# A change to a kernel

A Trainium2 kernel in Tile for eight cores. Each change is traced through the code before it is run; then its result is given, and at the end why.

## The inputs

From the reference program:

~~~python
D_MODEL = 1024
BATCH = 1
SEQ = 2048
DEPTH = 1
HEAD_DIM = 64
DIFF_HEADS = 4
DIFF_V_DIM = 2 * HEAD_DIM
SWA_Q_HEADS = 8
SWA_KV_HEADS = 2
SWA_GROUP = SWA_Q_HEADS // SWA_KV_HEADS
WINDOW = 128
Q_BLOCK = 128
ROPE_THETA = 10000.0
N_GROUPS = 4
EXPERTS_PER_GROUP = 8
N_EXPERTS = N_GROUPS * EXPERTS_PER_GROUP
TOP_K_IN_GROUP = 2
EXPERT_FF = 512
EXPERT_BLOCK = 256
EPS = 1e-6
NEG = -1e30
DIFF_QK_COLS = DIFF_HEADS * 2 * HEAD_DIM
DIFF_V_COLS = DIFF_HEADS * DIFF_V_DIM
SWA_Q_COLS = SWA_Q_HEADS * HEAD_DIM
SWA_KV_COLS = SWA_KV_HEADS * HEAD_DIM
IN_COLS = 2 * DIFF_QK_COLS + DIFF_V_COLS + SWA_Q_COLS + 2 * SWA_KV_COLS
MIX_WIDTH = DIFF_V_COLS + SWA_Q_COLS
SPLITS = [DIFF_QK_COLS, 2 * DIFF_QK_COLS, 2 * DIFF_QK_COLS + DIFF_V_COLS,
          2 * DIFF_QK_COLS + DIFF_V_COLS + SWA_Q_COLS,
          2 * DIFF_QK_COLS + DIFF_V_COLS + SWA_Q_COLS + SWA_KV_COLS]
kernel_name = "hymba_diffattn_swasink_hiermoe"
_drawn_inputs = setup_float32
def setup_float32(seed: int = 0) -> dict:
    key = jax.random.key(0)
    ks = jax.random.split(key, 20)
    f32 = jnp.float32
    L, D = DEPTH, D_MODEL
    nrm = lambda k, shape, s: jax.random.normal(k, shape, f32) * s
    return {
        "x": nrm(ks[0], (BATCH, SEQ, D), 1.0),
        "norm1_g": 1.0 + nrm(ks[1], (L, D), 0.05),
        "w_in": nrm(ks[2], (L, D, IN_COLS), D ** -0.5),
        "lambda_q1": nrm(ks[3], (L, HEAD_DIM), 0.1),
        "lambda_k1": nrm(ks[4], (L, HEAD_DIM), 0.1),
        "lambda_q2": nrm(ks[5], (L, HEAD_DIM), 0.1),
        "lambda_k2": nrm(ks[6], (L, HEAD_DIM), 0.1),
        "subln_g": 1.0 + nrm(ks[7], (L, DIFF_V_DIM), 0.05),
        "sinks": nrm(ks[8], (L, SWA_Q_HEADS), 0.5),
        "w_out": nrm(ks[9], (L, MIX_WIDTH, D), MIX_WIDTH ** -0.5),
        "norm2_g": 1.0 + nrm(ks[10], (L, D), 0.05),
        "w_router_group": nrm(ks[11], (L, D, N_GROUPS), D ** -0.5),
        "b_router_group": nrm(ks[12], (L, N_GROUPS), 0.01),
        "w_router_expert": nrm(ks[13], (L, D, N_EXPERTS), D ** -0.5),
        "b_router_expert": nrm(ks[14], (L, N_EXPERTS), 0.01),
        "w_gate": nrm(ks[15], (L, N_EXPERTS, D, EXPERT_FF), D ** -0.5),
        "w_up": nrm(ks[16], (L, N_EXPERTS, D, EXPERT_FF), D ** -0.5),
        "w_down": nrm(ks[17], (L, N_EXPERTS, EXPERT_FF, D), EXPERT_FF ** -0.5),
        "final_g": 1.0 + nrm(ks[18], (D,), 0.05),
    }
def setup_float32(seed=0):
    import zlib
    import numpy as np
    out = dict(_drawn_inputs(seed))
    spreads = {}
    factors = {'lambda_q2': 200.0,
     'sinks': 25.583,
     'b_router_group': 3.837,
     'b_router_expert': 3.902,
     'lambda_q1': 2.896}
    for name, (base, spread) in spreads.items():
        noise = np.random.default_rng([zlib.crc32(name.encode()), seed]).standard_normal(out[name].shape)
        drawn = base * np.exp(spread * noise) if base else spread * noise
        out[name] = __import__('jax').numpy.asarray(drawn.astype(out[name].dtype))
    for name, factor in factors.items():
        out[name] = (out[name] * factor).astype(out[name].dtype)
    return out
def setup_inputs():
    return {k: jnp.asarray(v).astype(jnp.bfloat16) for k, v in setup_float32(0).items()}
~~~

## The kernel

This version passes the check below. Parts that the changes do not touch are left out, as marked.

~~~python
import math
import ml_dtypes
import numpy as np
import concourse.bass as bass
from concourse import mybir
from concourse.replica_groups import get_cc_xor_peer_info
BF = mybir.dt.bfloat16
F32 = mybir.dt.float32
U32 = mybir.dt.uint32
I32 = mybir.dt.int32
ACT = mybir.ActivationFunctionType
ALU = mybir.AluOpType
AX = mybir.AxisListType
ENG = mybir.EngineType
G = [list(range(8))]
EPS = 1e-6
C = 32
N = 192
QK_LIMIT = 400.0
SINK_LIMIT = 60.0
PAIR_OF_ONES = float(np.array([0x3F803F80], np.uint32).view(np.float32)[0])
LAMBDA_INIT = 0.8 - 0.6 * math.exp(-0.3 * 0)
def input_shard_spec():
    a = ("core_a", "core_b", "hbm")
    return {"x": (None, a, None), "sinks": (None, a)}
def rope_tables():
    inv = (1.0 / (np.float32(10000.0) ** (np.arange(0, 64, 2, dtype=np.float32) / np.float32(64)))).astype(np.float32)
    ang = np.arange(2048, dtype=np.float32)[:, None] * inv[None, :]
    c, s = np.cos(ang).T, np.sin(ang).T
    t = np.stack([np.tile(c, (4, 1)), np.tile(s, (4, 1))], 1).astype(np.float32)
    return np.ascontiguousarray(t.reshape(128, 2, 8, 256).transpose(2, 0, 1, 3))
def const_table():
# ... lines 33 to 44 left out
    iot = np.tile(np.arange(1, C + 1, dtype=np.float32), (128, 1))
# ... lines 46 to 49 left out
def kernel(tc, ins, outs):
# ... lines 51 to 54 left out
    NCF = ct.shape[1]
# ... lines 56 to 58 left out
    mdram = nc.inline_tensor(np.tile((np.arange(8)[None, :] < np.arange(8)[:, None]).astype(np.float32)[:, None, :], (1, 128, 1)), name="before")
    idram = nc.inline_tensor(np.tile(np.concatenate([e32, e32 // 8])[None], (128, 1)).astype(np.float32), name="iotas")
    placed = []
    with tc.sbuf_pool(name="main", bufs=1) as pp:
        def A(name, shape, dt, p0, p1):
            n = 1
            for v in shape[1:]:
                n *= v
            n = -(-(n * mybir.dt.size(dt)) // 32) * 32
            o = 0
            busy = sorted((a, b) for a, b, q0, q1 in placed if q0 <= p1 and p0 <= q1)
            for a, b in busy:
                if o + n <= a:
                    break
                o = max(o, b)
            placed.append((o, o + n, p0, p1))
            return pp.tile(shape, dt, name=name, offset=o)
# ... lines 76 to 89 left out
        onesm = cb[:, 640:768]
        iotj = cb[:, 768:768 + C]
# ... lines 92 to 97 left out
        def load_in(lo, hi):
            nc.sync.dma_start(out=win[:, :, lo:hi], in_=w_in[:, :, lo:hi])
# ... lines 100 to 103 left out
        before = A("before", [128, 8], F32, 0, 9)
# ... lines 105 to 114 left out
        g2 = A("g2", [128, 8], BF, 0, 9)
# ... lines 116 to 118 left out
        with nc.allow_non_contiguous_dma(reason="small"):
# ... lines 120 to 122 left out
            nc.sync.dma_start(out=sub[:], in_=ins["subln_g"][0].rearrange("(p o) -> p o", o=1))
            nc.sync.dma_start(out=g2[:], in_=ins["norm2_g"][0].rearrange("(k p) -> p k", p=128))
            nc.sync.dma_start(out=wr[:, :, 0:4], in_=ins["w_router_group"][0].rearrange("(k p) n -> p k n", p=128))
            nc.sync.dma_start(out=wr[:, :, 8:40], in_=ins["w_router_expert"][0].rearrange("(k p) n -> p k n", p=128))
            nc.sync.dma_start(out=brb[:, 0:4], in_=ins["b_router_group"][0:1, :].to_broadcast([128, 4]))
            nc.sync.dma_start(out=brb[:, 8:40], in_=ins["b_router_expert"][0:1, :].to_broadcast([128, 32]))
            nc.sync.dma_start(out=iotas[:], in_=idram[:])
            nc.sync.dma_start(out=before[:], in_=mdram[bass.ds(pid, 1)].rearrange("o p s -> p (o s)"))
            nc.sync.dma_start(out=gf[:], in_=ins["final_g"].rearrange("(o d) -> o d", o=1).to_broadcast([128, 1024]))
        zer = A("zer", [128, 512], BF, 0, 4)
        nc.vector.memset(zer[:].bitcast(F32), 0.0)
# ... lines 134 to 137 left out
        def rstd_of(dst, ss, n, width):
            t = small.tile([128, 8], F32, name="rs_t")
            nc.vector.tensor_scalar(t[:, 0:width], ss, 1.0 / n, EPS, ALU.mult, ALU.add)
            return nc.gpsimd.tensor_tensor(dst, t[:, 0:width], mhalf[:, 0:width], ALU.pow)
        wloads = []
        wo = ins["w_out"][0].rearrange("(k p) n -> p k n", p=128)
# ... lines 144 to 152 left out
        def sync_after(x, first):
            tc.add_manual_dep(x.ins, first.ins.name, mybir.DependencyInfo(mybir.DependencyClass.Sync, mybir.DependencyReason.DATA), reason="order")
        def behind(x, first):
            tc.add_manual_dep(x.ins, first.ins.name, mybir.DependencyInfo(mybir.DependencyClass.NoSync, mybir.DependencyReason.SCHED_ONLY), reason="order")
        def busy(n, dst, first):
            for _ in range(n):
                w = nc.tensor.matmul(dst, zer[:, 0:128], zer[:], start=True, stop=True)
                if first is not None:
                    sync_after(w, first)
        def after(d, first):
            tc.add_manual_dep(d.ins, first.ins.name, mybir.DependencyInfo(mybir.DependencyClass.Sync, mybir.DependencyReason.DATA), reason="gate")
        def load_w(n, first):
            for _ in range(n):
                if wloads:
                    t, src = wloads.pop(0)
                    after(nc.sync.dma_start(out=t, in_=src), first)
        def exchange(pairs, pat="R p S f -> S p R f"):
            with tc.collective(replica_groups=G, shared_outs=[o for o, _ in pairs], sems=len(pairs)) as cc:
                incs = []
                for (o, i), s in zip(pairs, cc.sems):
                    incs.append(cc.remote_dma_broadcast_einops(o, i, remote_sem=s, rearrange=pat))
                for (o, i), s, n in zip(pairs, cc.sems, incs):
                    cc.wait_inc(s, n, acquire=[o])
        with tc.sbuf_pool(name="small", bufs=2) as small, tc.sbuf_pool(name="junkp", bufs=1) as junkp:
            warm = small.tile([128, 1], F32, name="warm")
# ... lines 178 to 183 left out
            vs = A("vs", [128, 8, 2, 194], BF, 0, 0)
            nc.gpsimd.memset(vs[:, :, :, 128:129], 1.0)
            nc.gpsimd.memset(vs[:, :, :, 193:194], 1.0)
            ss = small.tile([128, 2], F32, name="ss")
            for b in range(2):
                jk = junkp.tile([128, 1024], BF, name="junk")
# ... lines 190 to 192 left out
            for t in (k_all, q_all, sk_all, sq_all):
                for lo in (64, 96):
                    one = lo == 64 and t in (k_all, sk_all)
                    nc.gpsimd.memset(t[lo:lo + 32].rearrange("p r t -> p (r t)").bitcast(F32), PAIR_OF_ONES if one else 0.0)
            rr1 = A("rr1", [128, 2], F32, 0, 1)
            nc.vector.tensor_tensor(rr1[:], rs1[:], rs1[:], ALU.mult)
# ... lines 199 to 209 left out
            def bound_local(nsq, n, extra):
                okt = small.tile([128, 34], F32, name="okt")
                h = n // 2
                for b in range(2):
                    nc.vector.tensor_scalar(okt[:, h * b:h * b + h], nsq[:, b, :], rr1[:, b:b + 1], QK_LIMIT, ALU.mult, ALU.is_le)
                for lim, op in extra:
                    nc.vector.tensor_scalar(okt[:, n:n + 1], snf[:], lim, None, op)
                    n += 1
                okf = small.tile([128, 1], F32, name="okf")
                nc.vector.tensor_reduce(okf[:], okt[:, 0:n], AX.X, ALU.min)
                return okf
            def bound_sum(i, dst, okf):
                m = nc.tensor.matmul(dst, onef[:], okf[:], start=True, stop=True)
                nc.vector.tensor_scalar(okx[i][:].rearrange("p r o -> p (r o)"), dst.to_broadcast([128, 16]), 127.5, None, ALU.is_ge)
                return m
            def bound_all(i):
                okm = small.tile([1, 4], F32, name="okm")
                nc.gpsimd.tensor_tensor(okm[:], oka[i][0:1, 0:4, 0], oka[i][0:1, 4:8, 0], ALU.mult)
                nc.gpsimd.tensor_tensor(okm[:, 0:2], okm[:, 0:2], okm[:, 2:4], ALU.mult)
                nc.gpsimd.tensor_tensor(okm[:, 0:1], okm[:, 0:1], okm[:, 1:2], ALU.mult)
                return nc.gpsimd.tensor_copy(oki[i][:], okm[:, 0:1])
            qf = q_all[:].rearrange("p r t -> p (r t)")
            kf = k_all[:].rearrange("p r t -> p (r t)")
            def shift_diff(psT):
                jk = junkp.tile([128, 1024], BF, name="junk")
# ... lines 235 to 239 left out
                with tc.For_i(0, 16, 1) as i:
                    nc.vector.tensor_copy(qt, qf[:, bass.ds(i * 128, 128)])
                    nc.vector.tensor_copy(kt, kf[:, bass.ds(i * 128, 128)])
                    for o in range(4):
                        sx = psT.tile([128, 512], F32, name="tp")
                        nc.tensor.matmul(sx[:], qt, kf[:, 512 * o:512 * o + 512], start=True, stop=True)
                        nc.vector.tensor_reduce(mx[:, 4 * o:4 * o + 4], sx[:].rearrange("p (b k) -> p b k", k=128), AX.X, ALU.max)
                    sd = psT.tile([128, 512], F32, name="tp")
# ... lines 248 to 256 left out
                    tx = psT.tile([2, 128], BF, name="tp")
# ... lines 258 to 261 left out
            def send(o, i):
                sem = cc.sems[len(ccs)]
                ccs.append((o, sem, cc.remote_dma_broadcast_einops(o, i, remote_sem=sem, rearrange="R p S f -> S p R f")))
                pending.append(ccs[-1])
            def receive():
                for o, sem, n in pending:
                    cc.wait_inc(sem, n, acquire=[o])
                pending.clear()
            pending = []
            with tc.psum_pool(name="psT", bufs=2) as psT, tc.psum_pool(name="psN", bufs=1) as psN, tc.psum_pool(name="psA", bufs=2) as psA, tc.collective(replica_groups=G, shared_outs=[q_all[0:64], k_all[0:64], v_all[:].rearrange("p r b v -> p r (b v)"), oka[0][:], sk_all[0:64], sq_all[0:64]], sems=6) as cc:
                busy(7, psA.tile([128, 512], F32, name="rotps")[:], None)
                for b in range(2):
                    pt = psT.tile([128, 8, 128], BF, name="tp")
                    for k in range(8):
                        nc.tensor.transpose(pt[:, k, :], xt[:, b, k * 128:(k + 1) * 128], ident)
                    nc.vector.tensor_tensor(n1T[:, :, b * 128:(b + 1) * 128], pt[:], g1[:].unsqueeze(2).to_broadcast([128, 8, 128]), ALU.mult)
                rb = psN.tile([128, 512], F32, name="rb")
                for b in range(2):
                    dg = small.tile([128, 128], F32, name="dg")
# ... lines 281 to 285 left out
                def qk_pair(dst, col, grp, at, n=2, behind=None):
                    ps = psA.tile([128, 2, 256], F32, name="qkps")
# ... lines 288 to 292 left out
                    qb = small.tile([128, 2, 256], BF, name="qb")
                    nc.scalar.copy(qb[:, 0:n], ps[:, 0:n])
                    rp = psA.tile([128, 2, 256], F32, name="rotps")
                    nc.tensor.matmul(rp[:, 0:n].rearrange("p a b -> p (a b)"), rotm, qb[:, 0:n].rearrange("p a b -> p (a b)"), start=True, stop=True)
                    t1 = small.tile([128, 2, 256], F32, name="t1")
                    nc.vector.tensor_tensor(t1[:, 0:n], ps[:, 0:n], cosr[:].unsqueeze(1).to_broadcast([128, n, 256]), ALU.mult)
                    if grp == 0:
                        qq = small.tile([128, 2, 256], BF, name="qq")
                        nc.gpsimd.tensor_tensor(qq[:, 0:n], qb[:, 0:n], qb[:, 0:n], ALU.mult)
                    else:
                        nc.scalar.activation(qq1[:, at:at + n], qb[:, 0:n], ACT.Square)
                    t2 = small.tile([128, 2, 256], F32, name="t2")
                    nc.vector.tensor_tensor(t2[:, 0:n], rp[:, 0:n], sinr[:].unsqueeze(1).to_broadcast([128, n, 256]), ALU.mult)
                    for i in range(n if grp == 0 else 0):
                        for b in range(2):
                            nc.tensor.matmul(nsq0[:, b, at + 2 * i:at + 2 * i + 2], qq[:, i, b * 128:(b + 1) * 128], halves, start=True, stop=True)
                    if n == 2:
                        add = nc.vector.tensor_tensor(dst[:, 0::2, :], t1[:], t2[:], ALU.add)
                        if behind is not None:
                            sync_after(add, behind)
                        nc.scalar.copy(dst[0:64, 1::2, :], dst[64:128, 0::2, :])
                    else:
                        nc.vector.tensor_tensor(dst[:, 0, :], t1[:, 0, :], t2[:, 0, :], ALU.add)
                        nc.vector.tensor_copy(dst[0:64, 1:4, :], dst[0:64, 0:1, :].to_broadcast([64, 3, 256]))
                        nc.scalar.copy(dst[0:64, 4:8, :], dst[64:128, 0:1, :].to_broadcast([64, 4, 256]))
                for j in range(2):
                    qk_pair(qs[:, 4 * j:4 * j + 4], 256 * j, 0, 4 * j)
# ... lines 320 to 324 left out
                for b in range(2):
                    vp = psA.tile([128, 512], F32, name="qkps")
# ... lines 327 to 335 left out
                    sp = psA.tile([128, 128], F32, name="rotps")
                    for k in range(8):
                        mm = nc.tensor.matmul(sp[:], n1T[:, k, b * 128:(b + 1) * 128], win[:, k, 2176:2304], start=(k == 0), stop=(k == 7))
                    for g in range(2):
                        nc.vector.tensor_scalar(vs[:, 4 * g:4 * g + 4, b, 129:193], sp[:, g * 64:(g + 1) * 64].unsqueeze(1).to_broadcast([128, 4, 64]), rs1[:, b:b + 1], None, ALU.mult)
                receive()
                flag = bound_all(0)
# ... lines 343 to 345 left out
                with tc.If(okd < 1):
                    shift_diff(psT)
                qk_pair(sqs[:, 0:4], 1536, 1, 1, behind=flag)
                qk_pair(sqs[:, 4:8], 1792, 1, 3)
                send(sk_all[0:64], sks[0:64])
                send(sq_all[0:64], sqs[0:64])
                receive()
                lp = small.tile([128, 2, 64], F32, name="lp")
                lvv = lamv[:].rearrange("p (a b) d -> p a b d", b=2)
                nc.vector.tensor_tensor(lp[:], lvv[:, :, 0, :], lvv[:, :, 1, :], ALU.mult)
                ls = small.tile([128, 2], F32, name="ls")
                nc.vector.tensor_reduce(ls[:], lp[:], AX.X, ALU.add)
                le = small.tile([128, 2], F32, name="le")
# ... lines 359 to 364 left out
                esn = A("esn", [128, 16], F32, 0, 9)
                nc.scalar.activation(esn[:], snf[:].to_broadcast([128, 16]), ACT.Exp)
            sqf = sq_all[:].rearrange("p r t -> p (r t)")
            skf = sk_all[:].rearrange("p r t -> p (r t)")
# ... lines 369 to 374 left out
            def scratch(i, lo, hi):
                return ptt[i][:].bitcast(F32)[:, lo:hi]
            def shift_swa(psS, psO):
                nm, sc, m8 = scratch(14, 0, 256), scratch(14, 256, 512), scratch(15, 0, 8)
# ... lines 379 to 384 left out
                with tc.For_i(0, 16, 1) as i:
                    nc.vector.tensor_copy(q1, sqf[:, bass.ds(i * 128, 128)])
                    nc.vector.tensor_copy(k2[:, 128:256], skf[:, bass.ds(i * 128, 128)])
                    st = psS.tile([128, 4, 256], F32, name="st")
# ... lines 389 to 399 left out
                    tx = psO.tile([2, 128], BF, name="po")
# ... lines 401 to 404 left out
            with tc.psum_pool(name="psS", bufs=2) as psS, tc.psum_pool(name="psO", bufs=4) as psO:
                free = list(range(16))
                pts = {}
                def diff_scores(j, used):
                    def tile(pr):
                        st = psS.tile([128, 2, 512], F32, name="st")
                        ib = free.pop(0)
                        used.append(ib)
                        pt = ptt[ib][:].rearrange("p (a b) -> p a b", a=2)
                        r0 = max(0, 2 * pr - 4 * j)
                        for i in range(2):
                            kb = 2 * pr + i
                            last[0] = nc.tensor.matmul(st[:, i, 128 * r0:512], kf[:, kb * 128:(kb + 1) * 128], qf[:, j * 512 + 128 * r0:(j + 1) * 512], start=True, stop=True)
                            pts[(j, kb)] = pt[:, i, :]
                        ex = nc.scalar.activation(pt[:, :, 128 * r0:512], st[:, :, 128 * r0:512], ACT.Exp, scale=0.125)
                        for i in range(2):
                            r = 2 * pr + i - 4 * j
                            if r >= 0:
                                nc.vector.tensor_tensor(pt[:, i, 128 * r:128 * r + 128], pt[:, i, 128 * r:128 * r + 128], mcaus, ALU.mult)
                        if j < 3 or pr < 2:
                            load_w(1, ex)
                    return [lambda pr=pr: tile(pr) for pr in range(2 * j + 2)]
                def diff_pv(j, used):
                    po = []
                    def step(r):
                        if r % 2 == 0:
                            po.append(psO.tile([128, 2, 256], F32, name="po"))
                        qb = 4 * j + r
                        for kb in range(qb + 1):
                            nc.tensor.matmul(po[-1][:, r % 2, 0:129], pts[(j, kb)][:, 128 * r:128 * r + 128], va[:, kb, 0:129], start=(kb == 0), stop=(kb == qb))
                        if r % 2 == 1:
                            rl = small.tile([128, 2], F32, name="rl")
                            nc.vector.reciprocal(rl[:], po[-1][:, :, 128])
                            nc.vector.tensor_tensor(od[:, qb - 1:qb + 1, :], po[-1][:, :, 0:128], rl[:].unsqueeze(2).to_broadcast([128, 2, 128]), ALU.mult)
                        if r == 3:
                            free.extend(used)
                    return [lambda r=r: step(r) for r in range(4)]
                sts = {}
                def swa_scores(used):
                    def tile(g):
                        st = psS.tile([128, 4, 256], F32, name="st")
                        ib = free.pop(0)
                        used.append(ib)
                        pt = ptt[ib][:].rearrange("p (a b) -> p a b", a=4)
                        for i in range(4):
                            kb = 4 * g + i
                            w = 256 if kb < 15 else 128
                            nc.tensor.matmul(st[:, i, 0:w], skf[:, kb * 128:(kb + 1) * 128], sqf[:, kb * 128:kb * 128 + w], start=True, stop=True)
                            sts[kb] = pt[:, i, :]
                        n = 4 if g < 3 else 3
                        nc.scalar.activation(pt[:, 0:n], st[:, 0:n], ACT.Exp, scale=0.125)
                        nc.vector.tensor_tensor(pt[:, 0:n], pt[:, 0:n], mband.unsqueeze(1).to_broadcast([128, n, 256]), ALU.mult)
                        if g == 3:
                            nc.scalar.activation(pt[:, 3, 0:128], st[:, 3, 0:128], ACT.Exp, scale=0.125)
                            nc.vector.tensor_tensor(pt[:, 3, 0:128], pt[:, 3, 0:128], mcaus, ALU.mult)
                    return [lambda g=g: tile(g) for g in range(4)]
                def swa_pv(used):
                    def step(g):
                        po = psO.tile([128, 4, 128], F32, name="po")
# ... lines 464 to 468 left out
                        rl = small.tile([128, 4], F32, name="rls")
                        nc.vector.tensor_tensor(rl[:], po[:, :, 64], esn[:, 4 * g:4 * g + 4], ALU.add)
                        nc.vector.reciprocal(rl[:], rl[:])
                        nc.vector.tensor_tensor(osw[:, 4 * g:4 * g + 4, :], po[:, :, 0:64], rl[:].unsqueeze(2).to_broadcast([128, 4, 64]), ALU.mult)
                        if g == 3:
                            free.extend(used)
                    return [lambda g=g: step(g) for g in range(4)]
                def weave(xs, ys):
                    done = 0
                    for i, x in enumerate(xs):
                        x()
                        want = (i + 1) * len(ys) // len(xs)
                        for y in ys[done:want]:
                            y()
                        done = want
                last = [None]
                U = [[] for _ in range(5)]
                S = [diff_scores(j, U[j]) for j in range(4)]
                P = [diff_pv(j, U[j]) for j in range(4)]
                for t in S[0]:
                    t()
                npo = psO.tile([128, 512], F32, name="po")
# ... lines 491 to 514 left out
            sd = small.tile([128, 2, 4], F32, name="sd")
            d = A("d", [128, 2, 4, 128], F32, 2, 2)
            sqd = A("sqd", [128, 2, 4, 128], F32, 2, 2)
            rsd = small.tile([128, 2, 4], F32, name="rsd")
            odv = od_r[:].rearrange("p (h c) b v -> p c b h v", c=2)
            subs = small.tile([128, 1], F32, name="subs")
            nc.vector.tensor_scalar(subs[:], sub[:], 1.0 - LAMBDA_INIT, None, ALU.mult)
            oT = A("oT", [128, 8, 256], BF, 1, 2)
            for b in range(2):
                nc.gpsimd.tensor_copy(mix[:, b, 512:1024].rearrange("p (r v) -> p r v", v=64), osw_r[:, :, b, :])
            n2 = A("n2", [128, 2, 1024], BF, 2, 7)
            xhi = A("xhi", [128, 2, 1024], BF, 2, 3)
# ... lines 527 to 531 left out
            wrl = A("wrl", [128, 8, 40], BF, 1, 3)
            nc.gpsimd.tensor_tensor(wrf[:], wr[:], g2[:].unsqueeze(2).to_broadcast([128, 8, 40]), ALU.mult)
            nc.gpsimd.tensor_copy(wrh[:], wrf[:])
            nc.gpsimd.tensor_tensor(wrl[:], wrf[:], wrh[:], ALU.subtract)
            nc.vector.tensor_copy(br[:], brb[:])
            ss2 = small.tile([128, 4], F32, name="ss2")
            rs2 = small.tile([128, 2], F32, name="rs2")
            st2 = small.tile([128, 2], F32, name="st2")
            G1 = A("G1", [128, 2, 32], F32, 2, 7)
            OH = A("OH", [128, 2, 4, 8, C], BF, 2, 5)
            OHG = A("OHG", [128, 2, 4, 8 * C], BF, 2, 5)
            xc = [A(f"xc{e}", [128, 8, 256], BF, 3, 5) for e in range(4)]
            cown = A("cown", [128, 32], BF, 2, 5)
            call = A("call", [128, 8, 32], BF, 3, 5)
            cmine = A("cmine", [128, 8, 4], BF, 3, 5)
# ... lines 547 to 550 left out
            OHT = A("OHT", [128, 8, 256], BF, 4, 5)
            M = small.tile([128, 2, 32], BF, name="M")
# ... lines 553 to 555 left out
            x1p = [[psX1.tile([128, 512], F32, name=f"x1p{b}{h}") for h in range(2)] for b in range(2)]
            def chain(lgp):
                lg = small.tile([128, 2, 40], F32, name="lg")
                gv = small.tile([128, 2, 8], F32, name="gv")
                gi = small.tile([128, 2, 8], U32, name="gi")
                gif = small.tile([128, 2], F32, name="gif")
                el = small.tile([128, 2, 32], F32, name="el")
                ev = small.tile([128, 2, 8], F32, name="ev")
                eix = small.tile([128, 2, 8], U32, name="eix")
                eif = small.tile([128, 2, 2], F32, name="eif")
                m1 = small.tile([128, 2, 2, 32], F32, name="m1")
                for b in range(2):
                    nc.vector.scalar_tensor_tensor(lg[:, b, :], lgp[:, b, :], rs2[:, b:b + 1], br[:], ALU.mult, ALU.add)
                for b in range(2):
                    nc.vector.max(gv[:, b, :], lg[:, b, 0:8])
                for b in range(2):
                    nc.vector.max_index(gi[:, b, :], gv[:, b, :], lg[:, b, 0:8])
                nc.vector.tensor_copy(gif[:], gi[:, :, 0])
                for b in range(2):
                    nc.vector.tensor_scalar(el[:, b, :], iotag, gif[:, b:b + 1], -1e30, ALU.not_equal, ALU.mult)
                nc.vector.tensor_tensor(el[:], el[:], lg[:, :, 8:40], ALU.add)
                for b in range(2):
                    nc.vector.max(ev[:, b, :], el[:, b, :])
                for b in range(2):
                    nc.vector.max_index(eix[:, b, :], ev[:, b, :], el[:, b, :])
                nc.vector.tensor_copy(eif[:], eix[:, :, 0:2])
                nc.vector.tensor_tensor(m1[:], iota32.unsqueeze(1).unsqueeze(1).to_broadcast([128, 2, 2, 32]), eif[:].unsqueeze(3).to_broadcast([128, 2, 2, 32]), ALU.is_equal)
                nc.vector.tensor_tensor(M[:], m1[:, :, 0, :], m1[:, :, 1, :], ALU.add)
                return lg, gv, ev, m1
            def gates(first, lg, gv, ev, m1):
                ng = small.tile([128, 2], F32, name="ng")
                sync_after(nc.gpsimd.tensor_scalar(ng[:], gv[:, :, 0], -1.0, None, ALU.mult), first)
                ge = small.tile([128, 2, 4], F32, name="ge")
                gs = small.tile([128, 2], F32, name="gs")
                for b in range(2):
                    nc.scalar.activation(ge[:, b, :], lg[:, b, 0:4], ACT.Exp, bias=ng[:, b:b + 1], accum_out=gs[:, b:b + 1])
                dv = small.tile([128, 2], F32, name="dv")
                sync_after(nc.gpsimd.tensor_tensor(dv[:], ev[:, :, 1], ev[:, :, 0], ALU.subtract), first)
                e2 = small.tile([128, 2], F32, name="e2")
                nc.scalar.activation(e2[:], dv[:], ACT.Exp)
                w1 = small.tile([128, 2], F32, name="w1")
                nc.vector.scalar_tensor_tensor(w1[:], e2[:], 1.0, gs[:], ALU.add, ALU.mult)
                gg = small.tile([128, 2, 2], F32, name="gg")
                nc.vector.reciprocal(gg[:, :, 0], w1[:])
                nc.vector.tensor_tensor(gg[:, :, 1], gg[:, :, 0], e2[:], ALU.mult)
                nc.vector.tensor_tensor(m1[:], m1[:], gg[:].unsqueeze(3).to_broadcast([128, 2, 2, 32]), ALU.mult)
                nc.vector.tensor_tensor(G1[:], m1[:, :, 0, :], m1[:, :, 1, :], ALU.add)
            with tc.psum_pool(name="psB", bufs=1) as psB:
                for b in range(2):
                    pt = psB.tile([128, 4, 128], BF, name="tpa")
# ... lines 606 to 613 left out
                for b in range(2):
                    nc.vector.scalar_tensor_tensor(d[:, b], odv[:, 1, b], nlam[:], odv[:, 0, b], ALU.mult, ALU.add)
                    for h in range(4):
                        if b == 0:
                            sqi = nc.scalar.activation(sqd[:, b, h], d[:, b, h], ACT.Square, accum_out=sd[:, b, h:h + 1])
                        else:
                            nc.vector.tensor_tensor_reduce(sqd[:, b, h], d[:, b, h], d[:, b, h], 1.0, 0.0, ALU.mult, ALU.add, sd[:, b, h:h + 1])
                    if b == 0:
                        load_w(6, sqi)
                    rstd_of(rsd[:, b, :], sd[:, b, :], 128, 4)
                    nc.vector.tensor_tensor(mix[:, b, 0:512].rearrange("p (h v) -> p h v", v=128), d[:, b], rsd[:, b, :].unsqueeze(2).to_broadcast([128, 4, 128]), ALU.mult)
                    if b == 0:
                        busy(4, psB.tile([128, 512], F32, name="tpl")[:], early)
                    pt = psB.tile([128, 4, 128], BF, name="tpa")
                    for k in range(4):
                        early = nc.tensor.transpose(pt[:, k, :], mix[:, b, k * 128:(k + 1) * 128], ident)
                    if b == 0:
                        busy(3, psB.tile([128, 512], F32, name="tph")[:], early)
                    nc.scalar.activation(oT[:, 0:4, b * 128:(b + 1) * 128], pt[:], ACT.Copy, scale=subs[:])
                rp = psB.tile([128, 2, 40], F32, name="rp")
                for b in range(2):
                    jk = junkp.tile([128, 1024], BF, name="junk")
                    for h in range(2):
                        cs = slice(h * 512, (h + 1) * 512)
                        for k in range(4):
                            nc.tensor.matmul(x1p[b][h][:], oT[:, k, b * 128:(b + 1) * 128], wout[:, k, cs], start=False, stop=(k == 3))
                        nc.scalar.copy(xhi[:, b, cs], x1p[b][h][:])
                        nc.vector.tensor_tensor(xlo[:, b, cs], x1p[b][h][:], xhi[:, b, cs], ALU.subtract)
                        nc.scalar.activation(jk[:, cs], x1p[b][h][:], ACT.Square, scale=1.0 / 32.0, accum_out=ss2[:, 2 * b + h:2 * b + h + 1])
                        for xs_, xT_, nm in ((xhi, xhT, "tph"), (xlo, xlT, "tpl" if h == 0 else "tpa")):
                            pt = psB.tile([128, 4, 128], BF, name=nm)
                            for k in range(4):
                                nc.tensor.transpose(pt[:, k, :], xs_[:, b, (4 * h + k) * 128:(4 * h + k + 1) * 128], ident)
                            dst = xT_[:, 4 * h:4 * h + 4, b * 128:(b + 1) * 128]
                            lastc = nc.vector.tensor_copy(dst, pt[:])
                    nc.vector.tensor_scalar(st2[:, b:b + 1], ss2[:, 2 * b:2 * b + 1], ss2[:, 2 * b + 1:2 * b + 2], EPS, ALU.add, ALU.add)
                    pw = nc.gpsimd.tensor_tensor(rs2[:, b:b + 1], st2[:, b:b + 1], mhalf[:, 0:1], ALU.pow)
                for b in range(2):
                    for k in range(8):
                        nc.tensor.matmul(rp[:, b, :], xhT[:, k, b * 128:(b + 1) * 128], wrh[:, k, :], start=(k == 0), stop=False)
                        nc.tensor.matmul(rp[:, b, :], xhT[:, k, b * 128:(b + 1) * 128], wrl[:, k, :], start=False, stop=False)
                    for k in range(8):
                        rpm = nc.tensor.matmul(rp[:, b, :], xlT[:, k, b * 128:(b + 1) * 128], wrh[:, k, :], start=False, stop=(k == 7))
                busy(6, psB.tile([128, 512], F32, name="tph")[:], rpm)
                for b in range(2):
                    for h in range(2):
                        behind(nc.scalar.activation(n2[:, b, h * 512:(h + 1) * 512], x1p[b][h][:], ACT.Copy, scale=rs2[:, b:b + 1]), lastc)
                for t, r0, r1, v in ((cms, 0, 8, 0.0), (keep, 1, 8, 1.0), (keep, 0, 1, 0.0)):
                    sync_after(nc.gpsimd.memset(t[:, :, r0:r1], v), pw)
                for t in xc:
                    sync_after(nc.gpsimd.memset(t[:].bitcast(F32)[:, :, 16:N // 2], 0.0), pw)
                saved = chain(rp)
                cnp = psB.tile([128, 32], F32, name="tph")
                for b in range(2):
                    nc.tensor.matmul(cnp[:], onesm, M[:, b, :], start=(b == 0), stop=(b == 1))
                nc.vector.tensor_copy(cown[:], cnp[:])
                rk = psB.tile([128, 2, 32], F32, name="tpa")
                nc.tensor.matmul(rk[:, 0, :], uppr, M[:, 0, :], start=True, stop=True)
                nc.tensor.matmul(rk[:, 1, :], onesm, M[:, 0, :], start=True, stop=False)
                nc.tensor.matmul(rk[:, 1, :], uppr, M[:, 1, :], start=False, stop=True)
                nc.vector.scalar_tensor_tensor(pos[:], rk[:], 1.0, M[:], ALU.add, ALU.mult)
                posv = pos[:].rearrange("p b (r e) -> p b e r", e=4)
                for e in range(4):
                    for b in range(2):
                        ohi = nc.vector.tensor_tensor(OH[:, b, e], posv[:, b, e].unsqueeze(2).to_broadcast([128, 8, C]), iotj.unsqueeze(1).to_broadcast([128, 8, C]), ALU.is_equal)
                gates(ohi, *saved)
            g2f = small.tile([128, 8], F32, name="g2f")
            nc.vector.tensor_copy(g2f[:], g2[:])
            xsr = [A(f"xsr{i}", [128, 8, 8, C], BF, 4, 5) for i in range(4)]
            xss = [A(f"xss{i}", [128, 8, 8, C], BF, 4, 4) for i in range(4)]
            psG_cm = tc.psum_pool(name="psG", bufs=1)
            psG = psG_cm.__enter__()
            gps = [psG.tile([128, 2, 256], F32, name="gp0")]
            with tc.psum_pool(name="psC", bufs=3) as psC:
                with tc.collective(replica_groups=G, shared_outs=[t[:] for t in xsr] + [call[:], cmine[:]], sems=6) as cc:
                    n0 = cc.remote_dma_broadcast_einops(cmine[:], cown[:].rearrange("p (s e) -> p s e", e=4), remote_sem=cc.sems[4], rearrange="R p S f -> S p R f")
                    n1 = cc.remote_dma_broadcast_einops(call[:], cown[:], remote_sem=cc.sems[5], repeat="R p f -> S p R f")
                    for e in range(4):
                        for kp in range(4):
                            xp = psC.tile([128, 2, 256], F32, name="xp")
                            for i in range(2):
                                k = 2 * kp + i
                                for b in range(2):
                                    nc.tensor.matmul(xp[:, i, :], n2[:, b, k * 128:(k + 1) * 128], OH[:, b, e].rearrange("p r j -> p (r j)"), start=(b == 0), stop=(b == 1))
                            dst = xss[e][:, :, 2 * kp:2 * kp + 2, :].rearrange("p s k j -> p k s j")
                            srcv = xp[:].rearrange("p k (s j) -> p k s j", j=C)
                            if kp % 2 == 0:
                                for i in range(2):
                                    nc.scalar.activation(dst[:, i], srcv[:, i], ACT.Copy, scale=g2f[:, 2 * kp + i:2 * kp + i + 1])
                            else:
                                nc.vector.tensor_tensor(dst, srcv, g2[:, 2 * kp:2 * kp + 2].unsqueeze(2).unsqueeze(3).to_broadcast([128, 2, 8, C]), ALU.mult)
                        cc.remote_dma_broadcast_einops(xsr[e][:].rearrange("p r k c -> p r (k c)"), xss[e][:].rearrange("p r k c -> p r (k c)"), remote_sem=cc.sems[e], rearrange="R p S f -> S p R f")
                        if e == 0:
                            cc.wait_inc(cc.sems[4], n0, acquire=[cmine[:]])
                            cc.wait_inc(cc.sems[5], n1, acquire=[call[:]])
                    for i in range(4):
                        cc.wait_inc(cc.sems[i], 16, acquire=[xsr[i][:]])
            offi = A("offi", [1, 4, 8], I32, 4, 5)
            nc.vector.tensor_scalar(cms[:, :, 1:8], cmine[0:1, 0:7].rearrange("p r e -> p e r"), float(C), None, ALU.min)
            nc.vector.tensor_tensor_scan(offs[:].rearrange("p e r -> p (e r)"), keep[:].rearrange("p e r -> p (e r)"), cms[:].rearrange("p e r -> p (e r)"), 0.0, ALU.mult, ALU.add)
            nc.vector.tensor_copy(offi[:], offs[:])
            cbef = A("cbef", [128, 8, 32], F32, 4, 5)
            cnt = A("cnt", [128, 33], I32, 4, 7)
            cnf = A("cnf", [128, 33], F32, 4, 5)
            Gk = A("Gk", [128, 2, 32], F32, 4, 5)
            def limits(after):
                first = nc.vector.scalar_tensor_tensor(cbef[:], call[:], float(C), before[:].unsqueeze(2).to_broadcast([128, 8, 32]), ALU.min, ALU.mult)
                behind(first, after)
                nc.vector.tensor_reduce(lim[:], cbef[:].rearrange("p r e -> p e r"), AX.X, ALU.add)
                nc.vector.tensor_scalar(lim[:], lim[:], -1.0, float(N), ALU.mult, ALU.add)
                nc.vector.tensor_scalar(lim[:], lim[:], float(C), None, ALU.min)
                nc.vector.tensor_tensor(Gk[:], pos[:], lim[:].unsqueeze(1).to_broadcast([128, 2, 32]), ALU.is_le)
                nc.vector.tensor_tensor(Gk[:], Gk[:], G1[:], ALU.mult)
                nc.vector.tensor_tensor(cnf[:, 0:32], cown[:], lim[:], ALU.subtract)
                nc.vector.tensor_scalar(cnf[:, 0:32], cnf[:, 0:32], 0.0, None, ALU.max)
                nc.vector.tensor_reduce(cnf[:, 32:33], cnf[:, 0:32], AX.X, ALU.max)
                nc.vector.tensor_copy(cnt[:], cnf[:])
                for b in range(2):
                    for e in range(4):
                        ohv = OH[:, b, e].rearrange("p r (h j) -> p h r j", j=16)
                        gve = Gk[:, b, e::4].unsqueeze(1).unsqueeze(3).to_broadcast([128, 2, 8, 16])
                        nc.gpsimd.tensor_tensor(OHG[:, b, e].rearrange("p (h r j) -> p h r j", h=2, j=16), ohv, gve, ALU.mult)
            yr = [A(f"yr{i}", [128, 1024], BF, 5, 5) for i in range(8)]
            hTs = [A(f"hT{i}", [128, 4, 2, 128], BF, 5, 5) for i in range(2)]
            hcs = [A(f"hc{i}", [128, 4, 256], BF, 5, 5) for i in range(2)]
            sls = [A(f"sl{i}", [128, 256], F32, 5, 5) for i in range(2)]
            yss = [A(f"ys{i}", [128, 1024], BF, 5, 5) for i in range(3)]
            for t in hcs:
                nc.gpsimd.memset(t[:].bitcast(F32)[:, :, N // 2:128], 0.0)
            starts = {}
            def compact(e, after, first=0):
                loads, regs = nc.values_load_multi_w_load_instructions(offi[0:1, e, 1:8], engines=[ENG.DVE], min_val=0, max_val=7 * C, skip_runtime_bounds_check_because="each is a sum of at most 7 counts, all clamped to C")
                starts[e] = [0] + list(regs)
                for r in range(8):
                    o = starts[e][r]
                    m = nc.vector.tensor_copy(xc[e][:, :, 0:C] if r == 0 else xc[e][:, :, bass.ds(o, C)], xsr[e][:, r])
                    if r >= first:
                        behind(m, after)
                return m
            def spread(e):
                hc, hT = hcs[e % 2], hTs[e % 2]
                for r in range(8):
                    o = starts[e][r]
                    src = hc[:, :, 0:C] if r == 0 else hc[:, :, bass.ds(o, C)]
                    f = 0 if e else 2
                    nc.vector.tensor_copy(hT[:, f:, :, 16 * r:16 * r + 16], src[:, f:].rearrange("p f (h j) -> p f h j", j=16))
            with tc.psum_pool(name="psH", bufs=1) as psH, tc.psum_pool(name="psD", bufs=2) as psD:
                gps.append(psH.tile([128, 2, 256], F32, name="gp1"))
                def gate_up(e, f, after=None):
                    gp = gps[f % 2]
                    direct = e == 0 and f < 2
                    w_ = 256 if direct else N
                    for i, w in ((0, wg[e]), (1, wu[e])):
                        for k in range(8):
                            rhs = xsr[0][:, :, k, :] if direct else xc[e][:, k, 0:N]
                            mm = nc.tensor.matmul(gp[:, i, 0:w_], w[:, k, f * 128:(f + 1) * 128], rhs, start=(k == 0), stop=(k == 7))
                    load_w(12, mm)
                    sl = sls[f % 2]
                    nc.scalar.activation(sl[:, 0:w_], gp[:, 0, 0:w_], ACT.Silu)
                    if not direct:
                        hm = nc.vector.tensor_tensor(hcs[e % 2][:, f, 0:N], sl[:, 0:N], gp[:, 1, 0:N], ALU.mult)
                        if after is not None:
                            behind(hm, after)
                        return mm, hm
                    grid = [v.rearrange("p (s h j) -> p s h j", h=2, j=16) for v in (sl[:], gp[:, 1])]
                    hm = nc.vector.tensor_tensor(hTs[0][:, f].rearrange("p h (s j) -> p s h j", j=16), grid[0], grid[1], ALU.mult)
                    if after is not None:
                        behind(hm, after)
                    return mm, hm
                def combine(i, b):
                    for n in range(2):
                        nc.tensor.matmul(x1p[b][n][:], OHT[:, i, b * 128:(b + 1) * 128], yr[i][:, n * 512:(n + 1) * 512], start=False, stop=(i == 7), skip_group_check=True)
                with tc.collective(replica_groups=G, shared_outs=[t[:] for t in yr], sems=8) as cc:
# ... lines 787 to 793 left out
                    for e in range(4):
                        hT = hTs[e % 2]
                        spread(e)
                        if e < 3:
                            mm, _ = gate_up(e + 1, 0)
                            _, hm = gate_up(e + 1, 1)
                            if e < 2:
                                compact(e + 2, hm)
                        else:
                            for i in range(4):
                                cc.wait_inc(cc.sems[i], 16, acquire=[yr[i][:]])
# ... lines 805 to 807 left out
                        if e == 1:
                            for b in range(2):
                                pt = psD.tile([128, 8, 128], BF, name="dp")
# ... lines 811 to 813 left out
                        for h in range(2):
                            ys = yss[(e * 2 + h) % 3]
                            for n in range(2):
                                dp = psD.tile([128, 512], F32, name="dp")
                                for f in range(4):
                                    nc.tensor.matmul(dp[:], hT[:, f, h, :], wd[e][:, f, n * 512:(n + 1) * 512], start=(f == 0), stop=(f == 3))
                                if n == 0:
                                    nc.scalar.copy(ys[:, n * 512:(n + 1) * 512], dp[:])
                                else:
                                    nc.vector.tensor_copy(ys[:, n * 512:(n + 1) * 512], dp[:])
                            i = e * 2 + h
# ... lines 825 to 833 left out
            cv = nc.values_load(cnt[0:1, 32:33], min_val=0, max_val=256)
            slow_moe(tc, nc, ins, A, cv, cnt, lim, g2, n2, pos, G1, x1p, ident, wg, wu, wd)
            fin = A("fin", [128, 2, 1024], BF, 7.5, 8)
            fng = A("fng", [128, 2, 512], F32, 7.5, 8)
            outg = A("outg", [128, 2, 8, 1024], BF, 8, 8)
            ss3 = small.tile([128, 2, 2], F32, name="ss3")
            st3 = small.tile([128, 2], F32, name="st3")
            rs3 = small.tile([128, 2], F32, name="rs3")
            ov = out[0].rearrange("(r b p) d -> p b r d", b=2, p=128)
            with tc.collective(replica_groups=G, shared_outs=[outg[:]], sems=8) as cc:
# ... lines 844 to 849 left out
                def finish(b):
                    nc.vector.tensor_scalar(st3[:, b:b + 1], ss3[:, b, 0:1], ss3[:, b, 1:2], EPS, ALU.add, ALU.add)
                    nc.gpsimd.tensor_tensor(rs3[:, b:b + 1], st3[:, b:b + 1], mhalf[:, 0:1], ALU.pow)
                    nc.vector.tensor_tensor(fng[:, b], x1p[b][1][:], gf[:, hi], ALU.mult)
                    nc.vector.scalar_tensor_tensor(fin[:, b, lo], x1p[b][0][:], rs3[:, b:b + 1], gf[:, lo], ALU.mult, ALU.mult)
                    nc.scalar.activation(fin[:, b, hi], fng[:, b], ACT.Copy, scale=rs3[:, b:b + 1])
                finish(0)
                for arm in tc.SwitchCoreId([ENG.Pool, ENG.SP, ENG.DVE, ENG.Activation], n=128):
                    rank = arm.logical % 8
                    def route(r, arm=arm, rank=rank):
                        return get_cc_xor_peer_info(arm.logical - rank + r, r, node_id_4=arm.node_id_4)
                    me = route(rank)
                    for b in range(2):
# ... lines 863 to 868 left out
                    if rank == 0:
                        cc.wait_entry_barrier(synchronizes=[outg[:]])
                        last = None
                        for r0, r1, b in ((0, 1, 0), (1, 2, 0), (0, 1, 1), (1, 2, 1), (4, 6, 0), (2, 4, 0), (4, 6, 1), (6, 8, 0), (2, 4, 1), (6, 8, 1)):
                            src = fin[:, b:b + 1] if r0 == 0 else outg[:, b, r0:r1]
                            if r0:
                                tot = 2 * sum(bin(route(r).peer_dma_mask).count("1") for r in range(r0, r1))
                                cc.wait_inc(cc.sems[2 * groups.index((r0, r1)) + b], tot, acquire=[src])
                            dma = nc.sync.dma_start(out=ov[:, b, r0:r1], in_=src)
                            if last is not None:
                                behind(dma, last)
                            last = dma
            psX1_cm.__exit__(None, None, None)
def slow_moe(tc, nc, ins, A, cv, cnt, lim, g2, n2, pos, G1, x1p, ident, wg, wu, wd):
    with tc.If(cv > 0), tc.psum_pool(name="psL", bufs=1) as psL:
# ... lines 884 to 889 left out
        for b in range(2):
            nc.vector.tensor_tensor(gov[:, b, :], pos[:, b, :], lim[:], ALU.is_gt)
            nc.vector.tensor_tensor(gov[:, b, :], gov[:, b, :], G1[:, b, :], ALU.mult)
            pt = psL.tile([128, 8, 128], BF, name="tpl")
            for k in range(8):
                nc.tensor.transpose(pt[:, k, :], n2[:, b, k * 128:(k + 1) * 128], ident)
            nc.vector.tensor_tensor(n2T[:, :, b * 128:(b + 1) * 128], pt[:], g2[:].unsqueeze(2).to_broadcast([128, 8, 128]), ALU.mult)
        with tc.For_i(0, 32, 1) as e:
            ce = nc.values_load(cnt[0:1, bass.ds(e, 1)], min_val=0, max_val=256)
            with tc.If(ce > 0):
                for t, n in ((wg[0], "w_gate"), (wu[0], "w_up"), (wd[0], "w_down")):
                    nc.sync.dma_start(out=t[:], in_=ins[n][0, bass.ds(e, 1)].rearrange("o (k p) n -> p (o k) n", p=128))
                for f in range(4):
                    gp = psL.tile([128, 2, 256], F32, name="gpl")
# ... lines 904 to 908 left out
                for b in range(2):
                    for n in range(2):
                        dp = psL.tile([128, 512], F32, name="dpl")
# ... lines 912 to 918 left out
~~~

## The check

Each version is built for the chip and then run in the instruction-level simulator with its race detector on. The run must end, and the outputs must be finite and agree with the reference within bounds. A version can fail by a data race, a semaphore race, a deadlock, NaN or inf, wrong values, a read of memory that it has not written, or a refusal by the build. The simulator fills memory that was never written with NaN and refuses most reads of bytes that still belong to an earlier tile. Tile gives a tile its slot at its first write; tiles of one tag take their slots in the order in which the code first writes them, while other ready work may be reordered; a deadlock over slots is found when the kernel is built.

## Change 1, to the kernel above

~~~diff
--- before.py
+++ after.py
@@ -663,19 +663,22 @@
                 for t in xc:
                     sync_after(nc.gpsimd.memset(t[:].bitcast(F32)[:, :, 16:N // 2], 0.0), pw)
                 saved = chain(rp)
-                cnp = psB.tile([128, 32], F32, name="tph")
-                for b in range(2):
-                    nc.tensor.matmul(cnp[:], onesm, M[:, b, :], start=(b == 0), stop=(b == 1))
-                nc.vector.tensor_copy(cown[:], cnp[:])
                 rk = psB.tile([128, 2, 32], F32, name="tpa")
                 nc.tensor.matmul(rk[:, 0, :], uppr, M[:, 0, :], start=True, stop=True)
                 nc.tensor.matmul(rk[:, 1, :], onesm, M[:, 0, :], start=True, stop=False)
                 nc.tensor.matmul(rk[:, 1, :], uppr, M[:, 1, :], start=False, stop=True)
                 nc.vector.scalar_tensor_tensor(pos[:], rk[:], 1.0, M[:], ALU.add, ALU.mult)
+                cnp = psB.tile([128, 32], F32, name="tph")
+                for b in range(2):
+                    nc.tensor.matmul(cnp[:], onesm, M[:, b, :], start=(b == 0), stop=(b == 1))
+                nc.vector.tensor_copy(cown[:], cnp[:])
                 posv = pos[:].rearrange("p b (r e) -> p b e r", e=4)
                 for e in range(4):
                     for b in range(2):
-                        ohi = nc.vector.tensor_tensor(OH[:, b, e], posv[:, b, e].unsqueeze(2).to_broadcast([128, 8, C]), iotj.unsqueeze(1).to_broadcast([128, 8, C]), ALU.is_equal)
+                        eng = nc.vector if e < 3 else nc.gpsimd
+                        oh = eng.tensor_tensor(OH[:, b, e], posv[:, b, e].unsqueeze(2).to_broadcast([128, 8, C]), iotj.unsqueeze(1).to_broadcast([128, 8, C]), ALU.is_equal)
+                        if e < 3:
+                            ohi = oh
                 gates(ohi, *saved)
             g2f = small.tile([128, 8], F32, name="g2f")
             nc.vector.tensor_copy(g2f[:], g2[:])
~~~

### Trace

1. The diff in order.
   - Hunk line A: the `cnp` block (tag "tph" of `psB`, two matmuls with `onesm`, copy into `cown`) moves below the `rk`/`pos` block (tag "tpa").
   - Hunk line B: the eight one-hot builds into `OH[:, b, e]` go to `nc.vector` for e = 0..2 and to `nc.gpsimd` for e = 3.
   - Hunk line C: `ohi` becomes the last vector build, (e=2, b=1), instead of (e=3, b=1); `gates(ohi, *saved)` receives it.

2. The move: does anything between the old and new place read `cown` or `cnp`? The lines crossed are three `rk` matmuls and the `pos` operation. They read `uppr`, `onesm`, `M`, `rk`, and write `pos`. None names `cown`. Its first readers are the two `remote_dma_broadcast_einops` calls in the `psC` block and, later, `limits`. Both follow the new place.

3. Slots of "tph" and "tpa" with `bufs=1`. Before the change the "tph" order ends: transposes of `xhi` for (b=1, h=1), the `busy(6, ...)` tile, `cnp`. After it, the same order. "tpa" ends: transposes of `xlo` for (1,1), then `rk`, unchanged. Could the swap make a cycle? `rk` needs the last "tpa" tile released, which its `lastc` copy does; `cnp` needs the busy tile released, whose accessors are matmuls waiting on `rpm`. Neither release depends on `rk` or `cnp`. The tensor queue holds rk matmuls first, then cnp, and each waits only on `M` and older work. No cycle.

4. PSUM groups inside `rk`: `rk[:, 0, :]` starts and stops, then `rk[:, 1, :]` with start, then accumulate. The second start clears the bank's bits, after the first group is complete; nothing adds to column block 0 afterwards. `cnp` has another tag, hence another bank. The sums are the same as before.

5. Operands of the GpSimd build. `posv[:, b, 3]` is a view of `pos`; is `pos` in SBUF? Its allocation is left out, but GpSimd cannot be reading PSUM if it comes from `A`, which allocates from `pp`, an `sbuf_pool`; `pos` is also passed to `limits` and `slow_moe` after `psB` has closed, so it is not a `psB` tile. `iotj = cb[:, 768:768 + C]` is a slice of the constant table `cb`, whose allocation is also unprinted, with `ident`-style constants feeding matmuls, which read SBUF. `OH` is `A("OH", [128, 2, 4, 8, C], BF, 2, 5)`, SBUF.

6. Shape: `posv[:, b, 3]` is [128, 8] with element step 4; `unsqueeze(2).to_broadcast([128, 8, C])` gives [128, 8, 32] with step 0 inside. `iotj` is broadcast the other way. Output [128, 8, 32], 256 contiguous elements. Does GpSimd take `tensor_tensor` with a comparison? The printed GpSimd calls use `mult`, `subtract`, `pow`; `is_equal` is not among them. The Trainium skill's GPSIMD page describes elementwise `tensor_tensor` as a software loop computing in fp32, naming only add, and does not list the admitted ALU operations. Positions and iotas are small integers (at most 256), exact in either format, so a comparison gives 0 or 1. Legality of `is_equal` there stays the one point no line settles.

7. Ordering of the new writes. The GpSimd builds read `pos`, written on VectorE: a cross-engine read after write that Tile tracks by tile access. Readers of `OH[:, b, 3]`: the `xp` matmuls at e=3, and `OHG` products in `limits` on GpSimd. Tile adds the needed waits for both.

8. `ohi` with `gates`: `sync_after(..., first)` holds the `ng` and `dv` operations on GpSimd until `ohi`. With `ohi` at (2,1), a vector instruction, the GpSimd ones wait on DVE, whose work needs only `pos`. GpSimd queue: memsets behind `pw`, two e=3 builds behind `pos`, `ng`, `dv`. Could `ng` in front of a build stall DVE? The e=2 builds need nothing from GpSimd beyond earlier work such as `rs2`, so no loop. `ohi` is always bound, as e < 3 comes first. Data of `gates` comes from `lg`, `gv`, `ev`, `m1`, all complete via `chain`, and it does not touch `OH`.

9. Port contention: a DVE operation with two SBUF inputs and a GpSimd read share the port pair. The SBUF page calls this an exclusive lock that blocks, costing time and no data.

10. Weighing: no block lost its waits, no slot order changed, and the values are identical. The riskiest new access is the GpSimd write of `OH[:, b, 3]` against the tensor reads at e=3, closed by the dependency on the `OH` tile. The residue is a build refusal of `is_equal` on GpSimd. Forecast: the version passes.

Verdict before the run: it passes the check (chance of passing: 86 in 100).

### Result

The version was refused by the build.

~~~text
AssertionError: tensor_tensor on nc.gpsimd: is_equal with in0 dt.bfloat16, in1 dt.bfloat16 and out dt.bfloat16 has no Pool-engine datapath: with a floating-point out the Pool engine runs only pow, or add, subtract and mult on floating-point inputs (neuron-cc: NCC_IBIR766 "the Pool engine only supports pow/add/subtract/mult for float TensorTensor", or NCC_IXCG966 / NCC_IXCG083 when in0 is a 32- or 64-bit integer); use nc.vector.tensor_tensor
~~~

## Trying a fix

The build refuses `is_equal` in `tensor_tensor` on `nc.gpsimd`, with both inputs and the output bfloat16: for a floating-point output the Pool engine runs only pow, add, subtract and mult. The line `eng = nc.vector if e < 3 else nc.gpsimd` sends the two builds of `OH[:, b, 3]` there. Step 6 left this point open. A repair that keeps the sharing of work has to give Pool an admitted operation and still leave 0 or 1 in `OH`. Pool can subtract `iotj` from `posv`, and VectorE can then compare the difference with 0.0 in place. Moving the whole comparison back would undo the sharing of work. The other printed Pool `tensor_tensor` calls use only `mult`, `subtract` and `pow`, so they need no mending.

~~~diff
--- before.py
+++ after.py
@@ -676,8 +676,10 @@
                 for e in range(4):
                     for b in range(2):
-                        eng = nc.vector if e < 3 else nc.gpsimd
-                        oh = eng.tensor_tensor(OH[:, b, e], posv[:, b, e].unsqueeze(2).to_broadcast([128, 8, C]), iotj.unsqueeze(1).to_broadcast([128, 8, C]), ALU.is_equal)
+                        eng, op = (nc.vector, ALU.is_equal) if e < 3 else (nc.gpsimd, ALU.subtract)
+                        oh = eng.tensor_tensor(OH[:, b, e], posv[:, b, e].unsqueeze(2).to_broadcast([128, 8, C]), iotj.unsqueeze(1).to_broadcast([128, 8, C]), op)
                         if e < 3:
                             ohi = oh
+                        else:
+                            nc.vector.tensor_scalar(OH[:, b, e], OH[:, b, e], 0.0, None, ALU.is_equal)
                 gates(ohi, *saved)
             g2f = small.tile([128, 8], F32, name="g2f")
~~~

`subtract` on floating-point inputs is admitted by the message. The difference of two small integers is zero only where they are equal, and rounding cannot make a nonzero one zero, so the comparison gives the former values. The in-place step is a new Pool-to-VectorE dependency, which Tile tracks; `ohi` stays at e = 2 and needs nothing from it, so no cycle arises. No tile or space is added. The remaining risk is a second refusal or a fault the first one hid. Chance of passing: 91 in 100.

The patched version passed the check.

The run confirms that Pool takes the two subtractions and that the values stay within bounds; it was not run on a chip. The patch cures the fault for the check. It gives up part of the offload: VectorE still issues an instruction for each of the eight builds, and at e = 3 these now wait on Pool. The move of `cnp` and the place of `ohi` stay, neither tested alone. No other printed place needs mending.

## Why change 1 failed

The rule that decides the case comes from the message: an operation that VectorE takes is not thereby legal on the Pool engine, whose floating-point `tensor_tensor` has a short list of operations without comparisons. Before the change these lines were safe because all eight builds were issued on `nc.vector`. No ordering, slot or value is involved in the refusal.

On a chip. The build refuses this version, so no program exists and nothing reaches a chip.

The trace in hindsight. Step 6 met the deciding place and left it open: "Legality of `is_equal` there stays the one point no line settles". Step 10 then forecast a pass, in effect taking an operation as legal because nothing forbade it. Step 6 had noticed that the printed GpSimd calls use only `mult`, `subtract` and `pow`. Every printed comparison, such as the original `OH` build with `is_equal`, `limits` with `is_le` and the `m1` build, is on `nc.vector`; that pattern was the warning. It warranted much more weight on a refusal than the 14 in 100 that the forecast left for every kind of failure.

Step 5 said that `pos` is passed to `limits`; that function takes only `after` and reads `pos` from the enclosing scope, which does not change the step's conclusion. Step 7's ordering and step 9's port remark were beside the fault. The patched version keeps the moved `cnp` block and the earlier `ohi` and passes, which agrees with steps 3 and 8 that neither makes a cycle.

To carry over. When an elementwise operation moves to GpSimd, check its ALU operation as well as its memory: by this build's message a `tensor_tensor` there with a floating-point output takes only pow, or add, subtract and mult on floating-point inputs, so a comparison such as `is_equal` with such an output cannot be a `tensor_tensor` on GpSimd.
